# A change to a kernel

A Trainium2 kernel in Tile for eight cores. Each change is traced through the code before it is run; then its result is given, and at the end why.

## The inputs

From the reference program:

~~~python
D_MODEL = 2048
BATCH = 1
SEQ = 128
DEPTH = 2
DEC_BATCH = 1
DEC_SEQ = 512
PAST_LEN = 128
GRID_W = 64
N_DIR = 2
EPS = 1e-6
ROPE_BASE = 10000.0
GLA_HEADS = 6
GLA_DK = 64
GLA_DV = 128
GLA_WIDTH = GLA_HEADS * GLA_DV
GLA_QK_WIDTH = GLA_HEADS * GLA_DK
GLA_LORA = 16
GLA_CHUNK = 64
GLA_GATE_NORM = 16.0
GLA_LOG_DECAY_MIN = -1.0
CM_GROUPS = 4
CM_GROUP_DIM = 128
CM_WIDTH = CM_GROUPS * CM_GROUP_DIM
CM_CHUNK = 128
RW_HEADS = 12
RW_HEAD_DIM = 64
RW_WIDTH = RW_HEADS * RW_HEAD_DIM
RW_DECAY_LORA = 64
RW_ICLR_LORA = 64
RW_GN_EPS = 64e-5
MIX_WIDTH = GLA_WIDTH + CM_WIDTH + RW_WIDTH
SPLIT_SIZES = (GLA_QK_WIDTH, GLA_QK_WIDTH, GLA_WIDTH, GLA_WIDTH, GLA_LORA,
               CM_WIDTH, CM_WIDTH, CM_WIDTH,
               RW_WIDTH, RW_WIDTH, RW_WIDTH, RW_WIDTH, RW_DECAY_LORA, RW_ICLR_LORA)
IN_WIDTH = 7056
kernel_name = 'hybrid_gla_chunkmlp_rwkv7_dit_step'
_first_inputs = setup_float32
_narrow_inputs = setup_float32
~~~

The reference program's inputs, by name, type and shape, before any split over the cores:

~~~text
x_prompt: bfloat16 [1, 128, 2048]
x_sample: bfloat16 [1, 512, 2048]
state_gla: bfloat16 [1, 2, 2, 6, 64, 128]
state_rwkv: bfloat16 [1, 2, 2, 12, 64, 64]
c: bfloat16 [1, 2048]
c_ctx: bfloat16 [2048]
w_mod: bfloat16 [2, 2048, 6144]
b_mod: bfloat16 [2, 6144]
norm_w: bfloat16 [2, 2048]
w_in: bfloat16 [2, 2048, 7056]
w_out: bfloat16 [2, 2048, 2048]
gla_a2: bfloat16 [2, 2, 16, 384]
gla_a_bias: bfloat16 [2, 2, 384]
gla_norm_w: bfloat16 [2, 768]
cm_norm_w: bfloat16 [2, 512]
cm_ws: bfloat16 [2, 4, 128, 128]
cm_bs: bfloat16 [2, 4, 128]
rw_w0: bfloat16 [2, 2, 768]
rw_w2: bfloat16 [2, 2, 64, 768]
rw_a0: bfloat16 [2, 2, 768]
rw_a2: bfloat16 [2, 2, 64, 768]
rw_kk: bfloat16 [2, 768]
rw_ka: bfloat16 [2, 768]
rw_rk: bfloat16 [2, 12, 64]
rw_gn_w: bfloat16 [2, 768]
final_norm_w: bfloat16 [2048]
~~~

## The kernel

This version passes the check below. Parts that the changes do not touch are left out, as marked.

~~~python
import numpy as np
import ml_dtypes
from contextlib import ExitStack
from concourse import mybir
import concourse.bass as bass
ACT = mybir.ActivationFunctionType
ALU = mybir.AluOpType
BF = mybir.dt.bfloat16
F32 = mybir.dt.float32
I32 = mybir.dt.int32
NCORE = 8
T = 640
NT = 5
NCH = 10
HPO = 1200
C0 = float(np.exp(-0.5))
SEGS = ((0, 0, 128), (1, 128, 640))
def input_shard_spec():
    return {}
def _consts():
    p = np.arange(128)
    q = p % 64
    b = p // 64
    same = b[:, None] == b[None, :]
# ... lines 25 to 65 left out
    c["cos"] = np.concatenate([cos, cos], axis=0)
    c["sin"] = np.concatenate([sin, sin], axis=0)
    c = {k: c[k] for k in ("ident", "ones", "ones2", "tri", "bo", "cent", "id2", "mask", "eq", "rq", "ek", "rk_", "cos", "sin")}
    off, o = {}, 0
    for k, v in c.items():
        off[k] = (o, v.shape[1])
        o += v.shape[1]
    arr = np.concatenate([v.astype(np.float32) for v in c.values()], axis=1)
    return arr.astype(ml_dtypes.bfloat16), off
def kernel(tc, ins, outs):
    with ExitStack() as es:
        _build(es, tc, ins, outs)
def _build(es, tc, ins, outs):
    nc = tc.nc
    es.enter_context(nc.allow_low_precision(reason="bf16 data"))
    GR = [list(range(NCORE))]
    cst = es.enter_context(tc.sbuf_pool(name="cst", bufs=1))
    wp = es.enter_context(tc.sbuf_pool(name="wp", bufs=1))
    wp2 = es.enter_context(tc.sbuf_pool(name="wp2", bufs=2))
    wm_p = es.enter_context(tc.sbuf_pool(name="wm", bufs=2))
    big = es.enter_context(tc.sbuf_pool(name="bigs", bufs=1))
    st = es.enter_context(tc.sbuf_pool(name="st", bufs=1))
    roR = es.enter_context(tc.sbuf_pool(name="roR", bufs=13))
    roG = es.enter_context(tc.sbuf_pool(name="roG", bufs=12))
    rf = es.enter_context(tc.sbuf_pool(name="rf", bufs=1))
    tp = es.enter_context(tc.sbuf_pool(name="tp", bufs=2))
    t1p = es.enter_context(tc.sbuf_pool(name="t1p", bufs=1))
    pb = es.enter_context(tc.psum_pool(name="pb", bufs=1))
    psm = es.enter_context(tc.psum_pool(name="psm", bufs=4))
    pid = nc.partition_id()
    def tab(vals):
        e = vals[0]
        slope = vals[1] - vals[0]
        if slope:
            e = e + slope * pid
        for j in range(1, 8):
            d = vals[j] - vals[j - 1] - slope
            if d:
                e = e + d * ((pid + (8 - j)) >> 3)
        return nc.s_assert_within(e, min(vals), max(vals), skip_runtime_bounds_check_because="a table over the 8 core indices") if not isinstance(e, int) else e
    def PB(w="R"):
        return pb.tile([128, 1024], F32, name="pb" + w)
    def PS(dt=F32):
        return psm.tile([128, 512 if dt == F32 else 1024], dt, name="pst")
    def V(t, lo, n):
        return t[:, lo:lo + n]
    mm = nc.tensor.matmul
    arr, off = _consts()
    cdram = nc.inline_tensor(arr)
    CW = arr.shape[1]
    C = cst.tile([128, CW], BF, name="C")
    CE = off["tri"][0]
    nc.sync.dma_start(out=C[:, 0:CE], in_=cdram[:, 0:CE])
    def cc_(k, lo=0, n=None):
        o, w = off[k]
        return C[:, o + lo:o + (w if n is None else lo + n)]
    ident = cc_("ident")
    mk = np.zeros((8, 128, 4), np.float32)
    for c in range(8):
        mk[c, :64, 0] = 1.0
        mk[c, 64:, 0] = 1.0 if c >= 4 else 0.0
        mk[c, 64:, 1] = 0.0 if c >= 4 else 1.0
        mk[c, :, 2] = 1.0 if c < 6 else 0.0
        mk[c, :, 3] = 0.0 if c < 6 else 1.0
    mkd = nc.inline_tensor(mk)
    MK = cst.tile([128, 4], F32, name="MK")
    nc.sync.dma_start(out=MK[:], in_=mkd[bass.ds(pid, 1), :, :].rearrange("a p c -> (a p) c"))
    R = list(range(8))
    own64 = [64 * c for c in R]
    sec64 = [256 + 64 * c for c in R]
    glaH = [min(c, 5) for c in R]
    cmG = [128 * max(c - 6, 0) for c in R]
    cmR = [64 * (c ^ 4) for c in R]
    prm = cst.tile([128, 128], BF, name="prm")
    nc.vector.memset(prm[:], 0.0)
    ROW = {}
    rr = [0]
    def addrow(name, n, at=None):
        if at is not None:
            rr[0] = at
        ROW[name] = rr[0]
        rr[0] += n
        return ROW[name]
    def load_wmod(l, parts, r_=None):
        v = ins["w_mod"][l].rearrange("(kt p) n -> p kt n", p=128)
        r_ = {} if r_ is None else r_
        for s in parts:
            t = wm_p.tile([128, 16, 256], BF, name="wmod")
            nc.sync.dma_start(out=t[:], in_=v[:, :, bass.ds(256 * pid + 2048 * s, 256)])
            r_[s] = t
        return r_
    def two(v):
        return v.rearrange("r (a n) -> r a n", n=64)
    def pair_rows(v, r0, n):
        w = v.rearrange("r (g n) -> r g n", n=64)
        nc.scalar.dma_start(out=prm[r0:r0 + n, :].rearrange("r (a n) -> r a n", a=2), in_=w[:, bass.ds(pid, 2, step=4), :])
# ... lines 162 to 172 left out
    xin = st.tile([128, 2, T], BF, name="rh")[:].rearrange("p a b -> p (a b)").rearrange("p (t n) -> p t n", t=NT)
# ... lines 174 to 177 left out
    def late_params():
        r0 = addrow("rw_a0", 4, 64)
        pair_rows(ins["rw_a0"].rearrange("l d n -> (l d) n"), r0, 4)
        for nm in ("rw_kk", "rw_ka", "rw_gn_w"):
            r0 = addrow(nm, 2)
            pair_rows(ins[nm], r0, 2)
        r0 = addrow("rw_rk", 2)
        pair_rows(ins["rw_rk"].rearrange("l h n -> l (h n)"), r0, 2)
# ... lines 186 to 195 left out
    PR = cst.tile([128, 128], F32, name="PR")
    def prm_t(lo, hi_):
        pp_ = PS(BF)
        nc.tensor.transpose(pp_[:, 0:64], prm[lo:hi_, :], ident[lo:hi_, lo:hi_])
        nc.vector.tensor_copy(PR[:, lo:hi_], pp_[:, 0:64])
    prm_t(0, 64)
    def col(name, i=0):
        r = ROW[name] + i
        return PR[:, r:r + 1]
    t4 = [0, 0, 0, 0, 1, 1, 1, 1]
    oG = [0 if c < 6 else c - 5 for c in R]
    def offs(a, second):
        return tab([a + 64 * c for c in R]), tab(second)
    WSPEC = {
# ... lines 210 to 224 left out
    WORD = ["WA", "LO", "K", "R", "V", "QK", "GV", "RG", "GG"]
    def load_win(l, names, d=None, gate=None):
        v = ins["w_in"][l].rearrange("(kt p) n -> p kt n", p=128)
        d = {} if d is None else d
        for nm in names:
            t = wp.tile([128, 16, 16 if nm == "LO" else 128], BF, name="w" + nm)
            if gate is not None:
                gate(t)
                gate = None
            for lo, n, f in WSPEC[nm]:
                o = f()
                src = v[:, :, o:o + n] if isinstance(o, int) else v[:, :, bass.ds(o, n)]
                nc.sync.dma_start(out=t[:, :, lo:lo + n], in_=src)
            d[nm] = t
        return d
    def load_wout(l, gate=None):
        t = wp.tile([128, 8, 2, 256], BF, name="wout")
        v = ins["w_out"][l]
        if gate is not None:
            gate(t)
        cs = bass.ds(256 * pid, 256)
        nc.sync.dma_start(out=t[:, 0:6, 1, :], in_=v[0:768, cs].rearrange("(s p) n -> p s n", p=128))
        nc.sync.dma_start(out=t[:, 6:8, 1, :], in_=v[768:1024, cs].rearrange("(s p) n -> p s n", p=128))
        nc.sync.dma_start(out=t[0:64, :, 0, :], in_=v[1280:1792, cs].rearrange("(s p) n -> p s n", p=64))
        nc.sync.dma_start(out=t[64:128, 0:4, 0, :], in_=v[1024:1280, cs].rearrange("(s p) n -> p s n", p=64))
        nc.sync.dma_start(out=t[64:128, 4:8, 0, :], in_=v[1792:2048, cs].rearrange("(s p) n -> p s n", p=64))
        return t
    def load_small(l, eng):
        d = {}
        W2 = wp2.tile([128, 2, 128], BF, name="W2")
        A2 = wp2.tile([128, 2, 128], BF, name="A2")
# ... lines 256 to 263 left out
        GA2 = wp2.tile([128, 2, 64], BF, name="GA2")
        o = bass.ds(tab([64 * h for h in glaH]), 64)
        eng.dma_start(out=GA2[0:16], in_=ins["gla_a2"][l].rearrange("d r n -> r d n")[:, :, o])
        eng.dma_start(out=GA2[16:17], in_=ins["gla_a_bias"][l:l + 1][:, :, o])
        BSG = wp2.tile([128, 128], BF, name="BSG")
        gG = bass.ds(tab([max(c - 6, 0) for c in R]), 1)
        gR = bass.ds(tab([(c ^ 4) >> 1 for c in R]), 1)
        eng.dma_start(out=BSG[:], in_=ins["cm_bs"][l, gG, :].to_broadcast([128, 128]))
        BSR = wp2.tile([128, 128], BF, name="BSR")
        eng.dma_start(out=BSR[:], in_=ins["cm_bs"][l, gR, :].to_broadcast([128, 128]))
        WS = t1p.tile([128, 2, 128], BF, name="WS")
        eng.dma_start(out=WS[:, 0, :], in_=ins["cm_ws"][l, gG, :, :].rearrange("a i j -> (a i) j"))
        eng.dma_start(out=WS[:, 1, :], in_=ins["cm_ws"][l, gR, :, :].rearrange("a i j -> (a i) j"))
        SI = t1p.tile([128, 2, 128], BF, name="SI")
        nc.gpsimd.memset(SI[:], 0.0)
        for lo, b0 in ((0, [c for c in R]), (64, [4 + c for c in R])):
            eng.dma_start(out=SI[lo:lo + 64, :, lo:lo + 64],
                                in_=ins["state_rwkv"][0, l, :, bass.ds(tab(b0), 1), :, :].rearrange("d a v k -> v (d a) k"))
        SGI = wp2.tile([128, 128], BF, name="SGI")
        for d_ in range(2):
            eng.dma_start(out=SGI[64 * d_:64 * d_ + 64, :],
                                in_=ins["state_gla"][0, l, d_, bass.ds(tab(glaH), 1), :, :].rearrange("a k v -> (a k) v"))
        d.update(W2=W2, A2=A2, GA2=GA2, BSG=BSG, BSR=BSR, SGI=SGI, WS=WS, SI=SI)
        return d
    def derive(l, d):
        WS, SI, BSG, BSR = d["WS"], d["SI"], d["BSG"], d["BSR"]
        p = PS(BF)
        WST = wp2.tile([128, 2, 128], BF, name="WST")
        for i in range(2):
            nc.tensor.transpose(p[:, i * 128:(i + 1) * 128], WS[:, i, :], ident)
        nc.any.tensor_copy(WST[:].rearrange("p a n -> p (a n)"), p[:, 0:256])
        p = PS(BF)
        for i in range(2):
            nc.tensor.transpose(p[:, i * 128:(i + 1) * 128], SI[:, i, :], ident)
        SIT = wp2.tile([128, 2, 128], BF, name="SIT")
        nc.any.tensor_copy(SIT[:].rearrange("p a n -> p (a n)"), p[:, 0:256])
        PC = wp2.tile([128, 16], F32, name="PC")
        ka = col("rw_ka", l)
        nc.vector.tensor_scalar(PC[:, 0:1], ka, 0.5, None, ALU.mult)
        nc.vector.tensor_scalar(PC[:, 1:2], ka, -0.5, 1.0, ALU.mult, ALU.add)
        for d_ in range(2):
            nc.vector.tensor_scalar(PC[:, 2 + d_:3 + d_], col("rw_a0", 2 * l + d_), 0.5, None, ALU.mult)
        nc.vector.tensor_tensor(PC[:, 4:5], col("rw_gn_w", l), MK[:, 0:1], ALU.mult)
        nc.vector.tensor_tensor(PC[:, 5:6], col("cmR", l), MK[:, 1:2], ALU.mult)
        nc.vector.tensor_tensor(PC[:, 6:7], col("gla_norm", l), MK[:, 2:3], ALU.mult)
        nc.vector.tensor_tensor(PC[:, 7:8], col("cmG", l), MK[:, 3:4], ALU.mult)
        RKB = wp2.tile([128, 128], BF, name="RKB")
        nc.vector.tensor_tensor(PC[:, 8:9], col("rw_rk", l), MK[:, 0:1], ALU.mult)
        nc.vector.tensor_scalar(RKB[:], cc_("bo"), PC[:, 8:9], None, ALU.mult)
        nc.vector.tensor_scalar(BSG[:], BSG[:], MK[:, 3:4], None, ALU.mult)
        nc.vector.tensor_scalar(BSR[:], BSR[:], MK[:, 1:2], None, ALU.mult)
        d.update(WST=WST, SIT=SIT, PC=PC, RKB=RKB)
    xT = cst.tile([128, 2, T], F32, name="xT")
    for j in range(2):
        p = PS(BF)
        for t in range(NT):
            nc.tensor.transpose(p[:, t * 128:(t + 1) * 128], xin[:, t, j * 128:(j + 1) * 128], ident)
        nc.vector.tensor_copy(xT[:, j, :], p[:, 0:T])
    cr = ROW["cond"]
    sc_t = cst.tile([128, 32], F32, name="sc_t")
    nc.scalar.activation(sc_t[:], PR[:, cr:cr + 32], ACT.Tanh, scale=0.5)
    nc.vector.tensor_scalar(sc_t[:], sc_t[:], 0.5, 0.5, ALU.mult, ALU.add)
    SC = cst.tile([128, 2, 16], BF, name="SC")
    nc.vector.tensor_tensor(SC[:].rearrange("p a k -> p (a k)"), sc_t[:], PR[:, cr:cr + 32], ALU.mult)
    MOD = [cst.tile([128, 6, 2], F32, name=f"mod{l}") for l in range(2)]
    def modulation(l, wmod, parts):
        M = MOD[l]
        for s in parts:
            p = PS()
            for j in range(2):
                for kt in range(16):
# ... lines 335 to 344 left out
    def rsqrt_small(ps, n, scale, eps, op=ALU.add):
        xs = tp.tile([128, 10], F32, name="rs_x")
        y = tp.tile([128, 10], F32, name="rs_y")
        nc.vector.tensor_scalar(xs[:, 0:n], ps, scale, eps, ALU.mult, op)
        nc.gpsimd.tensor_tensor(y[:, 0:n], xs[:, 0:n], NHALF[:, 0:n], ALU.pow)
        return y
    def rsqrt_act(ps, n, scale, eps_ap):
        xs = tp.tile([128, 10], F32, name="rq_x")
        y = tp.tile([128, 10], F32, name="rq_y")
        nc.scalar.activation(xs[:, 0:n], ps, ACT.Sqrt, scale=scale, bias=eps_ap)
        nc.vector.reciprocal(y[:, 0:n], xs[:, 0:n])
        return y
    def stats(pieces, nh, rhs_n):
        p = PS()
        for t in range(NT):
            for i, (sq, rhs) in enumerate(pieces):
                mm(p[:, t * nh:(t + 1) * nh], lhsT=sq[:, t * 128:(t + 1) * 128], rhs=rhs,
                   start=i == 0, stop=i == len(pieces) - 1)
        return p[:, 0:NT * nh]
    def bcast(y, nh, which="R"):
        rep = tp.tile([128, NT, 128], BF, name="rep")
        w = 128 // nh
        nc.vector.tensor_copy(rep[:].rearrange("p t (h w) -> p (t h) w", w=w),
                              y[:, 0:NT * nh].unsqueeze(2).to_broadcast([128, NT * nh, w]))
        p = PB(which)
        for t in range(NT):
            mm(p[:, t * 128:(t + 1) * 128], lhsT=rep[:, t, :], rhs=ident, start=True, stop=True)
        return p[:, 0:T]
    def gather(dst, src, pat, tag):
        with tc.collective(replica_groups=GR, shared_outs=[dst], sems=1) as cc:
            (recv,) = cc.sems
            inc = cc.remote_dma_broadcast_einops(dst, src, remote_sem=recv, repeat=pat)
            cc.wait_inc(recv, inc, acquire=[dst])
    def rms(tag):
        sq = [sb("xsq0"), sb("xsq1")]
        for j in range(2):
            nc.scalar.activation(sq[j], xT[:, j, :], ACT.Square)
        p = stats([(sq[0], cc_("ones", 0, 1)), (sq[1], cc_("ones", 0, 1))], 1, 1)
        mine = tp.tile([128, NT], F32, name="ssm")
        every = tp.tile([128, 8, NT], F32, name="sse")
        nc.vector.tensor_copy(mine[:], p)
        gather(every[:], mine[:], "R p j -> S p R j", tag)
        tot = tp.tile([128, NT], F32, name="sst")
# ... lines 388 to 390 left out
    MT = cst.tile([128, 2, NCH, 128], BF, name="MT")
    nc.gpsimd.memset(MT[:], 0.0)
    ZB = cst.tile([128, 128], BF, name="ZB")
    nc.gpsimd.memset(ZB[:], 0.0)
    SH = cst.tile([128, 2, 80], BF, name="SH")
# ... lines 396 to 398 left out
    EPS = cst.tile([128, 2], F32, name="EPS")
    nc.gpsimd.memset(EPS[:, 0:1], 1e-6)
    nc.gpsimd.memset(EPS[:, 1:2], 64e-5)
    NHALF = cst.tile([128, 10], F32, name="NHALF")
    nc.gpsimd.memset(NHALF[:], -0.5)
    lnq = cst.tile([128, 1], F32, name="lnq")
    nc.gpsimd.memset(lnq[:], float(np.log(0.125)))
    def make_h(l, M, gate1=None, gate2=None):
        hT = big.tile([128, 8, 2, T], BF, name="xch")
# ... lines 408 to 410 left out
        h = st.tile([128, 2, T], BF, name="OM")
        for j in range(2):
            tmp = sb("htmp", dt=F32)
            nc.vector.tensor_tensor(tmp[:], xT[:, j, :], bc, ALU.mult)
            for cd, a, b in SEGS:
# ... lines 416 to 425 left out
    KTO = list(range(0, 16, 2)) + list(range(1, 16, 2))
    def gproj(hT, w, n, which):
        p = PB(which)
        for i, kt in enumerate(KTO):
            for a, b in ((0, 512), (512, T)):
                mm(p[0:n, a:b], lhsT=w[:, kt, 0:n], rhs=hT[:, kt // 2, kt % 2, a:b], start=i == 0, stop=i == 15)
            if i % 4 == 3:
                yield
        return p[0:n, 0:T]
    def shp(t, shape):
        if len(shape) == 2:
            return t[:]
        if len(shape) == 3:
            return t[:].rearrange("p (a b) -> p a b", a=shape[1])
        return t[:].rearrange("p (a b c) -> p a b c", a=shape[1], b=shape[2])
    def sb(name, shape=(128, T), dt=BF):
        if dt == F32:
            return shp(rf.tile([128, T], F32, name="rf"), shape)
        return shp(roR.tile([128, T], BF, name="roR"), shape)
    def sg(name, shape=(128, T)):
        return shp(roG.tile([128, T], BF, name="roG"), shape)
    def sk(name, shape=(128, T), dt=BF):
        return st.tile(list(shape), dt, name=name)
    def acp(out, in_):
        nc.scalar.activation(out, in_, ACT.Copy)
    def vcp(out, in_):
        nc.vector.tensor_copy(out, in_)
    ps_ = [slice(0, 64), slice(64, 128)]
    tri = [cc_("tri", 256 * d, 256) for d in range(2)]
    def silu_gate(p, tg, g, o):
        nc.scalar.activation(tg, p, ACT.Tanh, scale=0.5)
        nc.scalar.activation(g, p, ACT.Copy, scale=0.5)
        nc.vector.scalar_tensor_tensor(o, tg, 1.0, g, ALU.add, ALU.mult)
    def cm(vT, sqs, wst, bs, nw, rows, vcols, vt, out, u):
        p = PS(BF)
        for t in range(NT):
            nc.tensor.transpose(p[:, t * 128:(t + 1) * 128], vT[:, t * 128:(t + 1) * 128], ident)
        y = rsqrt_small(stats(sqs, 1, 1), NT, 1.0 / 128.0, 1e-6)
        nc.vector.tensor_tensor(vt, p[:, 0:T].rearrange("p (t n) -> p t n", n=128),
                                y[:, 0:NT].unsqueeze(2).to_broadcast([128, NT, 128]), ALU.mult)
        yield
        p = PB("G")
        for t in range(NT):
            mm(p[rows, t * 128:(t + 1) * 128], lhsT=vt[:, t, vcols], rhs=wst, start=True, stop=True)
        nc.vector.scalar_tensor_tensor(out[rows, :].rearrange("p (t n) -> p t n", n=128),
                                       p[rows, 0:T].rearrange("p (t n) -> p t n", n=128), nw[rows, :],
                                       bs[rows, :].unsqueeze(1).to_broadcast([bs[rows, :].shape[0], NT, 128]),
                                       ALU.mult, ALU.add)
        nc.vector.tensor_tensor(out[rows, :], out[rows, :], u[rows, :], ALU.mult)
        yield
    hi = slice(64, 128)
    def layer(l, hT, W, S, M, wout, wm, wm_next, S_next):
        PC = S["PC"]
        OMT = sk("OM", (128, 2, T))
        OM = [OMT[:, 0, :], OMT[:, 1, :]]
        SM = sk("SM", (128, 256))
        k, r, v, kkn, bon, rg = sk("k"), sk("r"), sk("v"), sk("kkn"), sk("bon"), sk("rg")
        ALS = sk("ALS", (128, 2, T))
        box = {}
        def run(g):
            while True:
                try:
                    next(g)
                except StopIteration as e:
                    return e.value
        def glgen():
# ... lines 492 to 494 left out
            acp(qk[:], p)
            p = PB("G")
            for t in range(NT):
                mm(p[:, t * 128:(t + 1) * 128], lhsT=ALS[0:17, 1, t * 128:(t + 1) * 128],
                   rhs=S["GA2"][0:17].rearrange("p d n -> p (d n)"), start=True, stop=True)
            yield
            ez = sg("ez")
# ... lines 502 to 510 left out
            VG = sg("VG", (128, NT, 128))
            p = PB("G")
            for t in range(NT):
                for d in range(2):
                    mm(p[ps_[d], t * 128:(t + 1) * 128], lhsT=la[:, t, d * 64:(d + 1) * 64], rhs=tri[d][:, 0:128],
                       start=True, stop=True)
            yield
            eb, enb = sg("eb"), sg("enb")
# ... lines 519 to 523 left out
            nc.scalar.activation(enb[:], p[:, 0:T], ACT.Exp, scale=-1.0)
            p = PS(BF)
            for t in range(NT):
                nc.tensor.transpose(p[:, t * 128:(t + 1) * 128], gv[:, t * 128:(t + 1) * 128], ident)
# ... lines 528 to 530 left out
            for e_, r_, ex in (("eq", "rq", eb), ("ek", "rk_", enb)):
                t1, t2 = sg("rt1"), sg("rt2")
                p = PB("G")
                for a, b in ((0, 512), (512, T)):
                    mm(p[:, a:b], lhsT=cc_(e_), rhs=qk[:, a:b], start=True, stop=True)
                nc.vector.tensor_tensor(t1[:], p[:, 0:T], cc_("cos"), ALU.mult)
                yield
                p = PB("G")
                for a, b in ((0, 512), (512, T)):
                    mm(p[:, a:b], lhsT=cc_(r_), rhs=qk[:, a:b], start=True, stop=True)
                nc.vector.tensor_tensor(t2[:], p[:, 0:T], cc_("sin"), ALU.mult)
                nc.gpsimd.tensor_tensor(t1[:], t1[:], t2[:], ALU.add)
# ... lines 543 to 561 left out
            for d in range(2):
                p = PS()
                for t in range(NT):
                    for q in range(2):
                        cs = slice(t * 128 + q * 64, t * 128 + q * 64 + 64)
                        mm(p[ps_[q], t * 64:(t + 1) * 64], lhsT=kg[ps_[d], cs], rhs=qt[ps_[d], cs], start=True, stop=True)
                nc.vector.tensor_tensor(AGm[:, d], p[:, 0:320].rearrange("p (t n) -> p t n", n=64),
                                        cc_("mask", 320 * d + 64, 64).unsqueeze(1).to_broadcast([128, NT, 64]), ALU.mult)
                yield
            KTT = sg("KTT", (128, NT, 128))
            p = PS(BF)
            for t in range(NT):
                nc.tensor.transpose(p[:, t * 128:(t + 1) * 128], kg[:, t * 128:(t + 1) * 128], ident)
            acp(KTT.rearrange("p t n -> p (t n)"), p[:, 0:T])
            yield
            NG = sk("NG", (128, NCH, 128))
            for q in range(2):
                for t in range(NT):
                    c = 2 * t + q
                    p = PS()
                    mm(p[:, 0:128], lhsT=KTT[ps_[q], t, :], rhs=VG[ps_[q], t, :], start=True, stop=True)
                    nc.scalar.activation(NG[:, c, :], p[:, 0:128], ACT.Copy, scale=eg[:, c:c + 1])
                    if t % 2:
                        yield
            SG = sk("SG", (128, NCH, 128))
# ... lines 587 to 606 left out
            for q in range(2):
                p = PS()
                for t in range(NT):
                    c = 2 * t + q
                    cs = slice(c * 64, c * 64 + 64)
                    po = p[:, t * 64:(t + 1) * 64]
                    mm(po, lhsT=SG[:, c, :], rhs=qt[:, cs], start=True, stop=False)
                    for d in range(2):
                        mm(po, lhsT=VG[ps_[q], t, :], rhs=AGm[ps_[q], d, t, :], start=False, stop=d == 1)
                pv = p[:, 0:320].rearrange("p (t n) -> p t n", n=64)
                vcp(og.rearrange("p (t q n) -> p t q n", q=2, n=64)[:, :, q, :], pv)
                nc.scalar.activation(osq.rearrange("p (t q n) -> p t q n", q=2, n=64)[:, :, q, :], pv, ACT.Square)
                yield
            y = rsqrt_small(stats([(osq, cc_("ones", 0, 1))], 1, 1), NT, 1.0 / 128.0, 1e-6)
            on = sg("on")
            nc.vector.scalar_tensor_tensor(on[:], og[:], PC[:, 6:7], bcast(y, 1, "G"), ALU.mult, ALU.mult)
            yield
            sqv = sg("cms")
            nc.gpsimd.tensor_tensor(sqv[:], qk[:], qk[:], ALU.mult)
            yield
            cmg = sg("cmo")
            yield from cm(qk, [(sqv, cc_("ones", 0, 1))], S["WST"][:, 0, :], S["BSG"], PC[:, 7:8], slice(0, 128),
                          slice(0, 128), sg("cmvt", (128, NT, 128)), cmg, gv)
            nc.vector.tensor_tensor(on[:], on[:], cmg[:], ALU.add)
            nc.vector.tensor_tensor(OM[1], on[:], gg[:], ALU.mult)
            OT = big.tile([128, 8, 2, T], BF, name="xch")
            box["OT"] = OT
            gather(OT[:, :, 1, :], OM[1], "R p f -> S p R f", f"og{l}")
            yield
            sq1, sq2 = sg("cms1"), sg("cms2")
            nc.vector.tensor_tensor(sq1[hi, :], k[hi, :], k[hi, :], ALU.mult)
            nc.vector.tensor_tensor(sq2[hi, :], v[hi, :], v[hi, :], ALU.mult)
            yield
            cmo = sg("cmo2")
            yield from cm(k, [(sq1[hi, :], cc_("ones", 0, 1)[hi, :]), (sq2[hi, :], cc_("ones", 0, 1)[hi, :])],
                          S["WST"][:, 1, :], S["BSR"], PC[:, 5:6], hi, hi, sg("cmvt", (128, NT, 128)), cmo, r)
            box["cmo"] = cmo
            yield
            if wm_next is not None:
                modulation(l + 1, wm_next, (1,))
                yield
                derive(l + 1, S_next)
        gen = glgen()
        hp = ExitStack()
        hp.enter_context(tc.high_priority(HPO))
        def fill(n=1):
            with tc.high_priority(-HPO):
                for _ in range(n):
                    try:
                        next(gen)
                    except StopIteration:
                        return False
            return True
        hs8 = sk("rh", (128, 2, T))[:].rearrange("p a f -> p (a f)").rearrange("p (r a f) -> p r a f", r=8, a=2)
        for j in range(2):
            vcp(hs8[:, :, j, :], hT[:, :, j, bass.ds(80 * pid, 80)])
        pw = PS()
        for i, kt in enumerate(KTO):
            mm(pw[:, 0:80], lhsT=W["WA"][:, kt, :], rhs=hs8[:, kt // 2, kt % 2, :], start=i == 0, stop=i == 15)
        for i, kt in enumerate(KTO):
            mm(pw[0:16, 128:208], lhsT=W["LO"][:, kt, :], rhs=hs8[:, kt // 2, kt % 2, :], start=i == 0, stop=i == 15)
        nc.scalar.activation(SH[0:64, 0, :], pw[0:64, 0:80], ACT.Tanh)
        vcp(SH[64:128, 1, :], pw[64:128, 0:80])
        vcp(SH[0:16, 1, :], pw[0:16, 128:208])
        gather(ALS[:].rearrange("p a (r f) -> p a r f", r=8), SH[:], "R p a f -> S p a R f", f"sh{l}")
        p = run(gproj(hT, W["K"], 128, "G"))
        acp(k[:], p)
        sqk = sb("sqk")
        nc.scalar.activation(sqk[:], p, ACT.Square, scale=col("rw_kk", l))
        nc.vector.tensor_scalar(kkn[:], p, col("rw_kk", l), None, ALU.mult)
        def w2(d):
            p = PB()
            for t in range(NT):
                mm(p[:, t * 128:(t + 1) * 128], lhsT=ALS[0:65, 0, t * 128:(t + 1) * 128], rhs=S["W2"][0:65, d, :],
                   start=True, stop=True)
            tw = sb("tw", dt=F32)
            nc.scalar.activation(tw[:], p[:, 0:T], ACT.Tanh, scale=0.5)
            lw = sb("lw", (128, NT, 128))
            nc.vector.tensor_scalar(lw.rearrange("p t n -> p (t n)"), tw[:], -0.5 * C0, -0.5 * C0, ALU.mult, ALU.add)
            return lw
        def a2(d):
            p = PB()
            for a, b in ((0, 512), (512, T)):
                mm(p[:, a:b], lhsT=S["A2"][64:128, d, :], rhs=ALS[64:128, 1, a:b], start=True, stop=True)
            ti = sb("ti")
            nc.scalar.activation(ti[:], p[:, 0:T], ACT.Tanh, scale=0.5, bias=PC[:, 2 + d:3 + d])
            kf = sb("kf")
            nc.vector.tensor_scalar(kf[:], ti[:], PC[:, 0:1], PC[:, 1:2], ALU.mult, ALU.add)
            nc.vector.tensor_scalar(ti[:], ti[:], -0.5, -0.5, ALU.mult, ALU.add)
            nc.vector.tensor_tensor(kf[:], k[:], kf[:], ALU.mult)
            return ti, kf
        y = rsqrt_small(stats([(sqk, cc_("ones2"))], 2, 2), 10, 1.0, 1e-24, ALU.max)
        pr = run(gproj(hT, W["R"], 128, "R"))
        acp(r[:], pr)
        nc.vector.tensor_tensor(kkn[:], kkn[:], bcast(y, 2), ALU.mult)
        pr = run(gproj(hT, W["V"], 128, "G"))
        LW = [w2(0)]
        IK = [a2(0)]
        acp(v[:], pr)
        fill(4)
        VT = sk("VT", (128, NT, 128))
        p = PS(BF)
        for t in range(NT):
            nc.tensor.transpose(p[:, t * 128:(t + 1) * 128], v[:, t * 128:(t + 1) * 128], ident)
        acp(VT[:].rearrange("p t n -> p (t n)"), p[:, 0:T])
        AR, BT, KT, EE = [], [], [], []
        ARA = sk("ar", (128, 2, 2, T))
        for d in range(2):
            ti, kd = IK[d]
            lw = LW[d]
            nc.vector.tensor_tensor(ti[:], kkn[:], ti[:], ALU.mult)
            pi = PB()
            for t in range(NT):
                mm(pi[:, t * 128:(t + 1) * 128], lhsT=lw[:, t, :], rhs=tri[d][:, 0:128], start=True, stop=True)
            eL, eN, eP = sb("eL"), sb("eN"), sb("eP")
            ee = sk(f"ee{d}", (128, NCH), F32)
# ... lines 723 to 726 left out
            fill(3)
            pe = PB()
            for t in range(NT):
                mm(pe[:, t * 128:(t + 1) * 128], lhsT=lw[:, t, :], rhs=tri[d][:, 128:256], start=True, stop=True)
            nc.scalar.activation(eP[:], pe[:, 0:T], ACT.Exp)
            ar = ARA[:, d]
# ... lines 733 to 747 left out
        MA = [sk(f"ma{t}", (128, 2, 2, 320)) for t in range(NT)]
        X = [sk(f"x{t}", (128, 4, 128)) for t in range(NT)]
        TOK = [sk(f"tok{t}", (128, 2, 2, 128)) for t in range(NT)]
# ... lines 751 to 753 left out
        def stA(t):
            ts = slice(t * 128, (t + 1) * 128)
            x, tok, ma = X[t], TOK[t], MA[t]
            for d in range(2):
                for h in range(2):
                    hs = ps_[h]
                    p = PS()
                    for q in range(2):
                        c0 = t * 128 + q * 64
                        cs = slice(c0, c0 + 64)
                        po = p[ps_[q], :]
                        mm(po[:, 0:128].rearrange("p (a n) -> p a n", a=2), lhsT=BT[d][hs, cs], rhs=AR[d][hs, :, cs],
                           start=True, stop=True)
                        mm(po[:, 128:256].rearrange("p (a n) -> p a n", a=2), lhsT=KT[d][hs, cs], rhs=AR[d][hs, :, cs],
                           start=True, stop=True)
                        mm(po[:, 256:320], lhsT=AR[d][hs, 0, cs], rhs=BT[d][hs, cs], start=True, stop=True)
                    nc.vector.tensor_tensor(ma[:, d, h, :], p[:, 0:320], cc_("mask", 320 * d, 320), ALU.mult)
                p = PS(BF)
                nc.tensor.transpose(p[:, 0:128], AR[d][:, 0, ts], ident)
                nc.tensor.transpose(p[:, 128:256], BT[d][:, ts], ident)
# ... lines 774 to 778 left out
        def stV(t):
            p = PS()
            for d in range(2):
                for h in range(2):
                    u = d * 2 + h
                    for q in range(2):
                        mm(p[ps_[q], u * 64:(u + 1) * 64], lhsT=MA[t][ps_[q], d, h, 128:192],
                           rhs=VT[ps_[q], t, h * 64:(h + 1) * 64], start=True, stop=True)
            acp(X[t][:, :, 64:128], p[:, 0:256].rearrange("p (u n) -> p u n", u=4))
        def stR(t, i):
            if i == 1:
                mav = MA[t][:].rearrange("p d h n -> p (d h) n")
                Q = [[mav[ps_[q], u, 256:320] for u in range(4)] for q in range(2)]
                QT = [[mav[ps_[q], u, 0:64] for u in range(4)] for q in range(2)]
            else:
                Q = [[QNs[t][ps_[q], u, 0, :] for u in range(4)] for q in range(2)]
                QT = [[QNs[t][ps_[q], u, 1, :] for u in range(4)] for q in range(2)]
            if i > 1:
                p2 = PS()
                for u in range(4):
                    for q in range(2):
                        mm(p2[ps_[q], u * 64:(u + 1) * 64], lhsT=Q[q][u], rhs=TTs[t][ps_[q], u, :], start=True, stop=True)
            if i < 6:
                p = PS()
                pv = p[:, 0:512].rearrange("p (u a n) -> p u a n", u=4, a=2)
                for u in range(4):
                    for q in range(2):
                        mm(pv[ps_[q], u, 0, :], lhsT=QT[q][u], rhs=Q[q][u], start=True, stop=True)
                        if i < 5:
                            mm(pv[ps_[q], u, 1, :], lhsT=Q[q][u], rhs=QT[q][u], start=True, stop=True)
                if i < 5:
                    acp(QNs[t][:].rearrange("p u a n -> p (u a n)"), p[:, 0:512])
# ... lines 811 to 815 left out
        def stX(t):
            p = PS()
            for u in range(4):
                for q in range(2):
                    mm(p[ps_[q], u * 128:(u + 1) * 128], lhsT=TTs[t][ps_[q], u, :], rhs=X[t][ps_[q], u, :], start=True, stop=True)
            acp(X[t][:].rearrange("p u n -> p (u n)"), p[:, 0:512])
        def stM(t):
            p = PB("R")
            pv = p[:].rearrange("p (q a d n) -> p q a d n", q=2, a=4, d=2)
            for q in range(2):
                for d in range(2):
                    for h in range(2):
                        u = 2 * d + h
                        mm(pv[ps_[h], q, 0, d, :], lhsT=X[t][ps_[q], u, 0:64], rhs=MA[t][ps_[q], d, h, 64:128], start=True, stop=True)
                        mm(pv[ps_[h], q, 1, d, :], lhsT=X[t][ps_[q], u, 0:64], rhs=TOK[t][ps_[q], d, 0, h * 64:(h + 1) * 64],
                           start=True, stop=True)
            ts = slice(t * 128, t * 128 + 128)
            for d in range(2):
                nc.vector.tensor_tensor(rh[:, d, ts].rearrange("p (q n) -> p q n", q=2), pv[:, :, 0, d, :],
                                        AR[d][:, 1, ts].rearrange("p (q n) -> p q n", q=2), ALU.add)
            for h in range(2):
                nc.vector.tensor_tensor(MT[ps_[h], :, 2 * t:2 * t + 2, h * 64:(h + 1) * 64].rearrange("p d q n -> p q d n"),
                                        pv[ps_[h], :, 1], cc_("id2")[ps_[h], :].unsqueeze(1).unsqueeze(1).to_broadcast([64, 2, 2, 64]),
                                        ALU.add)
        torder = [0, 1, 4, 2, 3]
        stages = [stA, stV] + [(lambda t, i=i: stR(t, i)) for i in range(1, 7)] + [stX, stM]
        for s_ in range(NT + len(stages) - 1):
            for j in range(NT):
                g = s_ - j
                if 0 <= g < len(stages):
                    stages[g](torder[j])
                    fill(1)
        p = PB()
        for a, b in ((0, 512), (512, T)):
            mm(p[:, a:b], lhsT=S["RKB"][:], rhs=ks[:, a:b], start=True, stop=True)
        nc.vector.tensor_tensor(bon[:], v[:], p[:, 0:T], ALU.mult)
        yp = [PS(), PS()]
        for q in range(2):
            mm(yp[q][:, 0:320], lhsT=ZB[:], rhs=cc_("cos", 0, 320), start=True, stop=False)
            for t in range(NT):
                for d in range(2):
                    for h in range(2):
                        ph = yp[q][ps_[h], t * 64:(t + 1) * 64]
                        mm(ph, lhsT=X[t][ps_[q], 2 * d + h, 64:128], rhs=MA[t][ps_[q], d, h, 64:128], start=False, stop=False)
                        mm(ph, lhsT=VT[ps_[q], t, h * 64:(h + 1) * 64], rhs=MA[t][ps_[q], d, h, 192:256],
                           start=False, stop=False)
        def inter(c):
            cs = slice(c * 64, c * 64 + 64)
            for d in range(2):
                mm(yp[c % 2][:, (c // 2) * 64:(c // 2) * 64 + 64], lhsT=SS[:, d, c, :], rhs=rh[:, d, cs],
                   start=False, stop=d == 1 and c < 2)
        SS = sk("SS", (128, 2, NCH, 128))
        SF = sk("SF", (128, 2, 128))
        for d in range(2):
            for first, n in ((0, 2), (2, 8)):
                order = list(range(first, first + n))
                if d == 1:
                    order = order[::-1]
                if first == 0:
                    nc.vector.memset(SS[:, d, order[0], :], 0.0)
                else:
                    vcp(SS[:, d, order[0], :], S["SIT"][:, d, :])
        def sstep(d, c, dst):
            t, q = c // 2, c % 2
            p = PS()
            mm(p[:, 0:128], lhsT=ZB[:], rhs=ZB[:], start=True, stop=False)
            for h in range(2):
                po = p[ps_[h], h * 64:(h + 1) * 64]
                mm(po, lhsT=TOK[t][ps_[q], d, 0, h * 64:(h + 1) * 64], rhs=X[t][ps_[q], 2 * d + h, 64:128],
                   start=False, stop=False)
                mm(po, lhsT=TOK[t][ps_[q], d, 1, h * 64:(h + 1) * 64], rhs=VT[ps_[q], t, h * 64:(h + 1) * 64],
                   start=False, stop=False)
            mm(p[:, 0:128], lhsT=MT[:, d, c, :], rhs=SS[:, d, c, :], start=False, stop=True)
            nc.vector.tensor_scalar(dst, p[:, 0:128], EE[d][:, c:c + 1], None, ALU.mult)
        for d in range(2):
# ... lines 891 to 894 left out
            fill(1)
        done = set()
        for i in range(7):
            for d in range(2):
                c, c2 = (2 + i, 3 + i) if d == 0 else (9 - i, 8 - i)
                sstep(d, c, SS[:, d, c2, :])
                fill(1)
            if i >= 3:
                for c in ([5, 6] if i == 3 else [8 - i, 3 + i]):
                    if c >= 2 and c <= 9 and c not in done:
                        done.add(c)
                        inter(c)
        for c in range(10):
            if c not in done:
                inter(c)
        p = PS(BF)
        for d in range(2):
            nc.tensor.transpose(p[:, d * 128:(d + 1) * 128], SF[:, d, :], ident)
        for h in range(2):
            acp(SM[ps_[h], 0:128].rearrange("p (d n) -> p d n", d=2),
                p[ps_[h], 0:256].rearrange("p (d n) -> p d n", d=2)[:, :, h * 64:(h + 1) * 64])
        while fill(1):
            pass
        nc.gpsimd.tensor_tensor(bon[hi, :], bon[hi, :], box["cmo"][hi, :], ALU.add)
        yb = sb("yb")
        for q in range(2):
            (acp if q else vcp)(yb.rearrange("p (t q n) -> p t q n", q=2, n=64)[:, :, q, :],
                                yp[q][:, 0:320].rearrange("p (t n) -> p t n", n=64))
        p = PB()
        yc, ysq = sb("yc"), sb("ysq")
        for e in range(2):
            mm(p[:, 512 * e:512 * e + 320], lhsT=cc_("cent"), rhs=yb[:, 320 * e:320 * e + 320], start=True, stop=True)
        for e in range(2):
            vcp(yc[:, 320 * e:320 * e + 320], p[:, 512 * e:512 * e + 320])
            nc.scalar.activation(ysq[:, 320 * (1 - e):320 * (1 - e) + 320], p[:, 512 * (1 - e):512 * (1 - e) + 320], ACT.Square)
        y = rsqrt_act(stats([(ysq, cc_("ones2"))], 2, 2), 10, 1.0 / 64.0, EPS[:, 1:2])
        yn = sb("yn")
        nc.vector.scalar_tensor_tensor(yn[:], yc[:], PC[:, 4:5], bcast(y, 2), ALU.mult, ALU.mult)
        nc.vector.tensor_tensor(yn[:], yn[:], bon[:], ALU.add)
        nc.vector.tensor_tensor(OM[0], yn[:], rg[:], ALU.mult)
        OT = box["OT"]
        hp.close()
        gather(OT[:, :, 0, :], OM[0], "R p f -> S p R f", f"or{l}")
        SA = sk("SS", (128, 2, NCH, 128))[:].rearrange("p a b c -> p (a b c)")[:, 0:2048].rearrange("p (r n) -> p r n", r=8)
        gather(SA, SM[:], "R p n -> S p R n", f"s{l}")
        for d in range(2):
            nc.sync.dma_start(out=outs[3][0, l, d, 0:8].rearrange("h v k -> v h k"), in_=SA[0:64, :, d * 64:(d + 1) * 64])
            nc.sync.dma_start(out=outs[3][0, l, d, 8:12].rearrange("h v k -> v h k"), in_=SA[64:128, 4:8, d * 64:(d + 1) * 64])
            nc.sync.dma_start(out=outs[2][0, l, d].rearrange("h k v -> k h v"), in_=SA[ps_[d], 0:6, 128:256])
        pp = [PB("R"), PB("G")]
        for sl, j in ((1, 0), (1, 1), (0, 0), (0, 1)):
            for kt in range(8):
                for a, b in ((0, 512), (512, T)):
                    mm(pp[j][:, a:b], lhsT=wout[:, kt, sl, j * 128:(j + 1) * 128], rhs=OT[:, kt, sl, a:b],
                       start=sl == 1 and kt == 0, stop=sl == 0 and kt == 7)
        for j in range(2):
            for cd, a, b in SEGS:
# ... lines 952 to 956 left out
    def gate1(t):
        vcp(C[0:1, CE:CE + 1], t[0:1, 0:1])
        nc.sync.dma_start(out=C[:, CE:CW], in_=cdram[:, CE:CW])
        load_win(0, WORD[:2], win0)
    def gate2(h):
        load_win(0, WORD[2:], win0, lambda t: vcp(t[0:1, 0, 0:1], h[0:1, 1, T - 1:T]))
        late["wout0"] = load_wout(0)
        load_wmod(0, (2,), wmod0)
        load_wmod(1, (0,), wmod1)
        late["S1"] = load_small(1, nc.sync)
        load_wmod(1, (1,), wmod1)
        late["win1"] = load_win(1, WORD)
        load_wmod(1, (2,), wmod1)
    hT0 = make_h(0, MOD[0], gate1, gate2)
    prm_t(64, 128)
    derive(0, S0)
    layer(0, hT0, win0, S0, MOD[0], late["wout0"], wmod0, wmod1, late["S1"])
    def gate3(h):
        late["wout1"] = load_wout(1, lambda t: vcp(t[0:1, 0, 0, 0:1], h[0:1, 1, T - 1:T]))
    hT1 = make_h(1, MOD[1], None, gate3)
    layer(1, hT1, late["win1"], late["S1"], MOD[1], late["wout1"], wmod1, None, None)
    bc, _ = rms("f")
    yT = sk("OM", (128, 2, T))
    for j in range(2):
        nc.vector.scalar_tensor_tensor(yT[:, j, :], xT[:, j, :], col("final", j), bc, ALU.mult, ALU.mult)
    yt = sk("rh", (128, 2, T))[:].rearrange("p a b -> p (a b)").rearrange("p (t n) -> p t n", t=NT)
    for j in range(2):
        p = PS(BF)
        for t in range(NT):
            nc.tensor.transpose(p[:, t * 128:(t + 1) * 128], yT[:, j, t * 128:(t + 1) * 128], ident)
        nc.any.tensor_copy(yt[:, :, j * 128:(j + 1) * 128], p[:, 0:T].rearrange("p (t n) -> p t n", n=128))
    YA = big.tile([128, 8, NT, 256], BF, name="xch")
    gather(YA[:], yt, "R p t n -> S p R t n", "y")
    nc.sync.dma_start(out=outs[0][0].rearrange("p (s n) -> p s n", s=8), in_=YA[:, :, 0, :])
    for t in range(4):
        nc.sync.dma_start(out=outs[1][0, t * 128:(t + 1) * 128, :].rearrange("p (s n) -> p s n", s=8), in_=YA[:, :, t + 1, :])
~~~

## The check

Each version is built for the chip and then run in the instruction-level simulator with its race detector on. The run must end, and the outputs must be finite and agree with the reference within bounds. A version can fail by a data race, a semaphore race, a deadlock, NaN or inf, wrong values, a read of memory that it has not written, or a refusal by the build. The simulator fills memory that was never written with NaN and refuses most reads of bytes that still belong to an earlier tile. Tile gives a tile its slot at its first write; tiles of one tag take their slots in the order in which the code first writes them, while other ready work may be reordered; a deadlock over slots is found when the kernel is built.

## Change 1, to the kernel above

~~~diff
--- before.py
+++ after.py
@@ -91,7 +91,9 @@
     tp = es.enter_context(tc.sbuf_pool(name="tp", bufs=2))
     t1p = es.enter_context(tc.sbuf_pool(name="t1p", bufs=1))
     pb = es.enter_context(tc.psum_pool(name="pb", bufs=1))
-    psm = es.enter_context(tc.psum_pool(name="psm", bufs=4))
+    psm = es.enter_context(tc.psum_pool(name="psm", bufs=3))
+    psg = es.enter_context(tc.psum_pool(name="psg", bufs=1))
+    inG = [False]
     pid = nc.partition_id()
     def tab(vals):
         e = vals[0]
@@ -106,7 +108,8 @@
     def PB(w="R"):
         return pb.tile([128, 1024], F32, name="pb" + w)
     def PS(dt=F32):
-        return psm.tile([128, 512 if dt == F32 else 1024], dt, name="pst")
+        pool, nm = (psg, "psg") if inG[0] else (psm, "pst")
+        return pool.tile([128, 512 if dt == F32 else 1024], dt, name=nm)
     def V(t, lo, n):
         return t[:, lo:lo + n]
     mm = nc.tensor.matmul
@@ -291,12 +294,12 @@
         WST = wp2.tile([128, 2, 128], BF, name="WST")
         for i in range(2):
             nc.tensor.transpose(p[:, i * 128:(i + 1) * 128], WS[:, i, :], ident)
-        nc.any.tensor_copy(WST[:].rearrange("p a n -> p (a n)"), p[:, 0:256])
+        nc.vector.tensor_copy(WST[:].rearrange("p a n -> p (a n)"), p[:, 0:256])
         p = PS(BF)
         for i in range(2):
             nc.tensor.transpose(p[:, i * 128:(i + 1) * 128], SI[:, i, :], ident)
         SIT = wp2.tile([128, 2, 128], BF, name="SIT")
-        nc.any.tensor_copy(SIT[:].rearrange("p a n -> p (a n)"), p[:, 0:256])
+        nc.vector.tensor_copy(SIT[:].rearrange("p a n -> p (a n)"), p[:, 0:256])
         PC = wp2.tile([128, 16], F32, name="PC")
         ka = col("rw_ka", l)
         nc.vector.tensor_scalar(PC[:, 0:1], ka, 0.5, None, ALU.mult)
@@ -457,10 +460,11 @@
         nc.scalar.activation(g, p, ACT.Copy, scale=0.5)
         nc.vector.scalar_tensor_tensor(o, tg, 1.0, g, ALU.add, ALU.mult)
     def cm(vT, sqs, wst, bs, nw, rows, vcols, vt, out, u):
+        y = rsqrt_small(stats(sqs, 1, 1), NT, 1.0 / 128.0, 1e-6)
+        yield
         p = PS(BF)
         for t in range(NT):
             nc.tensor.transpose(p[:, t * 128:(t + 1) * 128], vT[:, t * 128:(t + 1) * 128], ident)
-        y = rsqrt_small(stats(sqs, 1, 1), NT, 1.0 / 128.0, 1e-6)
         nc.vector.tensor_tensor(vt, p[:, 0:T].rearrange("p (t n) -> p t n", n=128),
                                 y[:, 0:NT].unsqueeze(2).to_broadcast([128, NT, 128]), ALU.mult)
         yield
@@ -650,12 +654,13 @@
         hp = ExitStack()
         hp.enter_context(tc.high_priority(HPO))
         def fill(n=1):
+            inG[0] = True
             with tc.high_priority(-HPO):
                 for _ in range(n):
-                    try:
-                        next(gen)
-                    except StopIteration:
+                    if next(gen, 0) == 0:
+                        inG[0] = False
                         return False
+            inG[0] = False
             return True
         hs8 = sk("rh", (128, 2, T))[:].rearrange("p a f -> p (a f)").rearrange("p (r a f) -> p r a f", r=8, a=2)
         for j in range(2):
@@ -849,7 +854,8 @@
         for a, b in ((0, 512), (512, T)):
             mm(p[:, a:b], lhsT=S["RKB"][:], rhs=ks[:, a:b], start=True, stop=True)
         nc.vector.tensor_tensor(bon[:], v[:], p[:, 0:T], ALU.mult)
-        yp = [PS(), PS()]
+        ypt = PB("R")
+        yp = [ypt[:, 0:512], ypt[:, 512:1024]]
         for q in range(2):
             mm(yp[q][:, 0:320], lhsT=ZB[:], rhs=cc_("cos", 0, 320), start=True, stop=False)
             for t in range(NT):
@@ -920,7 +926,7 @@
         for q in range(2):
             (acp if q else vcp)(yb.rearrange("p (t q n) -> p t q n", q=2, n=64)[:, :, q, :],
                                 yp[q][:, 0:320].rearrange("p (t n) -> p t n", n=64))
-        p = PB()
+        p = PB("G")
         yc, ysq = sb("yc"), sb("ysq")
         for e in range(2):
             mm(p[:, 512 * e:512 * e + 320], lhsT=cc_("cent"), rhs=yb[:, 320 * e:320 * e + 320], start=True, stop=True)
@@ -984,7 +990,7 @@
         p = PS(BF)
         for t in range(NT):
             nc.tensor.transpose(p[:, t * 128:(t + 1) * 128], yT[:, j, t * 128:(t + 1) * 128], ident)
-        nc.any.tensor_copy(yt[:, :, j * 128:(j + 1) * 128], p[:, 0:T].rearrange("p (t n) -> p t n", n=128))
+        nc.vector.tensor_copy(yt[:, :, j * 128:(j + 1) * 128], p[:, 0:T].rearrange("p (t n) -> p t n", n=128))
     YA = big.tile([128, 8, NT, 256], BF, name="xch")
     gather(YA[:], yt, "R p t n -> S p R t n", "y")
     nc.sync.dma_start(out=outs[0][0].rearrange("p (s n) -> p s n", s=8), in_=YA[:, :, 0, :])
~~~

### Trace

1. Hunks in order.
- Pools: `psm` 4→3 buffers; new PSUM pool `psg` with 1; flag list `inG`.
- `PS`: tag `psg` when `inG[0]` is true, else `pst`.
- `derive`: two `nc.any.tensor_copy` become `nc.vector.tensor_copy` (WST, SIT).
- `cm`: the statistics move before the transposes, with a new `yield`.
- `fill`: sets and clears `inG[0]`; `next(gen, 0) == 0` replaces the exception.
- `yp`: two halves of one `PB("R")` tile instead of two `PS()` tiles.
- `cent` matmuls: `PB()` (tag pbR) becomes `PB("G")`.
- Final `yt` copy: `nc.any` becomes `nc.vector`.

2. PSUM space. `PB` is 1024 fp32 = 4096 bytes, two banks, tags pbR and pbG, one buffer each: 4 banks. `pst` is 2048 bytes for either dtype (512×4 or 1024×2), three slots: 3 banks. `psg` adds 1. The total is 8 of 8, as before.

3. Does the flag follow the generator? `fill` sets `inG[0] = True`, advances, and clears it on both exits. Every printed `yield` is bare, `gproj`'s included, so a live step returns None, and `None == 0` is False. Exhaustion returns 0, so `return False` ends `while fill(1)`. The first `next` starts the body, hence no generator tile is made under the false flag. The last step runs `modulation(l + 1, ...)`, and then `derive(l + 1, ...)`, with it true; the later `stats` for `rsqrt_act` sees it false. `inG` is a list in `_build`, visible to `PS` and to `layer`. Closed.

4. One `psg` slot: does any step write a second PS tile while an earlier one is still to be read? That would be a cycle if that read depends on the second tile, as the slot comes at first write in code order.
- VG: transposes of `gv` into a `PS(BF)`; its evacuation lies in the omitted lines 528 to 530. The next printed allocation there is `PB("G")`.
- AGm, d=0: ten matmuls, then the masked multiply reads `p`; d=1 starts after it in code. KTT: transposes, then `acp`.
- NG: c=0 matmul then ACT copy; c=2, a middle c=5, last c=9 likewise. Each tile is read before the next one is written.
- osq: q=0 tile takes 15 matmuls, then `vcp` and Square read it; q=1 follows. `stats` then writes its tile, read by the first line of `rsqrt_small`.
- `bcast(y, 1, "G")` uses pbG, not psg.

5. `cm` in the old order would have been `p = PS(BF)` with transposes, then `stats` writing a second tile, then the read of `p`: with one slot, a wait on itself. In the new order `stats` writes, `nc.vector.tensor_scalar(xs..., ps, ...)` reads, and only then the transposes write. The transposed tile is read by the `vt` multiply in the same step. The cycle does not arise.

6. Does `y` survive the new yield? It is tag `rs_y`, two buffers. Main code calls `rsqrt_small` once in the layer, before `fill(4)`; its later statistic is `rsqrt_act` with tags `rq_x`, `rq_y`. No printed line between writes another `rs_y`; a third would in any case only wait for the release. The inputs `sqv`, `sq1`, `sq2` are written in earlier steps. `vt` is still first written before `out`, so the roG order among these holds.

7. The extra yield shifts later generator steps against main code by one, then two. The shared data are `k`, `v`, `r` (read), `box`, `OM[1]` and `OT`. Printed main code after the stages writes `bon`, `SS`, `SF`, `SM[.., 0:128]`; `bon` meets `cmo` only after `while fill(1)`. So `box["cmo"]` and `box["OT"]` exist when read.

8. `derive` in the generator: WST transposes, VectorE copy, SIT transposes, VectorE copy: one live tile. VectorE reads of bf16 PSUM into SBUF are legal by the Trainium skill's PSUM page. `modulation` with parts (1,) starts one tile; its evacuation is omitted (lines 335 to 344), as are lines 502 to 510, 543 to 561 and 587 to 606 of `glgen`. No finding is drawn from them.

9. Three `pst` slots in main code. `stR` at i=2 holds `p2` and `p`: two. `stA` writes a tile, masks it, then the next; `stV`, `stX`, `sstep` hold one. The old two-slot hold by `yp` is gone, so demand fell. The slots do not run short in the printed lines.

10. `ypt = PB("R")`. The preceding pbR tile is the RKB product, read into `bon` before `ypt` is written. Its last reads are the two `yb` copies. What else writes pbR between? `sstep` and the SF transposes use PS; printed generator lines ask for "G"; `stM` is over. The next pbR request would have been the `cent` tile, now "G". `bcast(y, 2)` for `yn` asks for R after the `yb` copies. No printed cycle.

11. `cent` on pbG: the generator has run out by then, so its last pbG tile, in the second `cm`, has its read in earlier code. `cent` reads `yb`, written from `ypt`. `p` is read by `vcp` and Square; `pp[1]` uses G afterwards. All edges point backward.

12. Accumulation bits of `yp`. `yp[0]` is columns 0:512, `yp[1]` 512:1024, each a 2 KiB bank. The PSUM page states that `first_mm` clears the bank of the output only, so `start=True` for q=1 does not clear q=0. Each opening ZB product writes columns 0:320 on 128 partitions; all later ones have `start=False`. `inter` runs 5,6, then 4,7, 3,8, 2,9, then 0 and 1, where `stop` is set: one for each bank. Sums match the old ones.

13. Collisions: at the end VectorE reads bank 0 and ScalarE bank 1 of `ypt`; different banks do not collide. For `cent`, at e=0 VectorE reads columns 0:320 and ScalarE 512:832, at e=1 they swap; Tile orders same-bank pairs on two engines. `yp[q]` is an access pattern now, and further slicing of one is used by `po[:, 0:128]` in `stA`. The `yt` copy on VectorE has the same operands.

14. Forecast: no fault follows from the printed lines. The riskiest access is `ypt` holding the only pbR slot across the state scan; next is the single `psg` slot, closed by the `cm` reorder. What remains is the omitted generator lines. The version is expected to pass.

Verdict before the run: it passes the check (chance of passing: 87 in 100).

### Result

The version passed the check.

## Why change 1 passed

A near version deadlocked:

~~~text
concourse.bass_interp.DeadlockException: Deadlock detected!
Tile wout_2856 (needed by I-2858, InstDMACopy from kernel.py::249) is waiting for a slot of tag 'wout' (without tag= or offset=, a tile's tag is its name) of pool 'wp' (bufs=1); all of that tag's slots are held by wout_387.
Tile psg_1905 (needed by I-1906, InstMatmult from kernel.py::364) is waiting for a slot of tag 'psg' (without tag= or offset=, a tile's tag is its name) of pool 'psg' (bufs=1); all of that tag's slots are held by psg_1899.
If the tiles on a line above must be live at the same time, raise bufs= for their tag or give some of them another tag.
[cut]
~~~

From that version to this one:

~~~diff
--- before.py
+++ after.py
@@ -461,8 +461,9 @@
         nc.vector.scalar_tensor_tensor(o, tg, 1.0, g, ALU.add, ALU.mult)
     def cm(vT, sqs, wst, bs, nw, rows, vcols, vt, out, u):
+        y = rsqrt_small(stats(sqs, 1, 1), NT, 1.0 / 128.0, 1e-6)
+        yield
         p = PS(BF)
         for t in range(NT):
             nc.tensor.transpose(p[:, t * 128:(t + 1) * 128], vT[:, t * 128:(t + 1) * 128], ident)
-        y = rsqrt_small(stats(sqs, 1, 1), NT, 1.0 / 128.0, 1e-6)
         nc.vector.tensor_tensor(vt, p[:, 0:T].rearrange("p (t n) -> p t n", n=128),
                                 y[:, 0:NT].unsqueeze(2).to_broadcast([128, NT, 128]), ALU.mult)
~~~

The change gives all `PS` tiles of the generator a single PSUM slot: `psg = es.enter_context(tc.psum_pool(name="psg", bufs=1))`. It could most easily have broken in `cm`, the printed generator helper that used two `PS` tiles at once. In the old order `p = PS(BF)` is filled by transposes, then `stats(sqs, 1, 1)` asks for a second tile, and only the later multiply reads `p` together with `y`. The first tile cannot be released before that multiply. The multiply needs `y`, `y` needs the statistics, and the statistics need the slot.

`y = rsqrt_small(stats(sqs, 1, 1), NT, 1.0 / 128.0, 1e-6)`, placed before `p = PS(BF)`, breaks the circle: the first line of `rsqrt_small` reads the statistics and writes its result to SBUF, the slot is freed, and the transposes take it.

The near version differs in this order and in the added `yield`, which takes no slot. Its message has psg_1905, needed by a matmul, waiting for the slot held by psg_1899; line 364 is the `mm` in `stats` (line 361 of the first kernel plus the three lines added above it), and the five numbers between 1899 and 1905 fit the five transposes of `cm`, so the pair is the `stats` tile and the transposed tile. The `wout` line is likely a consequence: the second layer's weights wait for the first layer's tile, whose reads come after the stuck generator.

The rule comes from the message: a tile waits while all of its tag's slots are held by live tiles. The cycle was found by Tile while building, so no program reached a chip.

The trace in hindsight. The forecast was right. Step 5 decided it: it names the old order's wait on itself and the reorder that removes it, and the near version's message supports that. Step 4 checked the other printed generator tiles one at a time.

Recounted: banks 4 + 3 + 1 = 8; NG matmuls over c = 0 to 9; 15 matmuls per `osq` tile (5 × 3); `yp` halves of 2048 bytes. All hold.

Step 3 has one false detail: `modulation(l + 1, wm_next, (1,))` and `derive(l + 1, S_next)` are separated by a `yield`, so `modulation` runs in the step before the last and only `derive` in the last. The flag is true in both, so the conclusion stands.

Step 8 left the tiles in the omitted parts of `glgen` and in `modulation` open; the pass settles that they cause no slot cycle under the builder. Step 9 covered printed lines only, and the pass settles `pst` with three slots likewise.

To carry over. When code is moved to a one-buffer PSUM pool, check each helper for a second tile that is first written while an earlier one still awaits a reader that depends on the second.
